# A change to a kernel

A Trainium2 kernel in raw Bass. Each change is traced through the code before it is run; then its result is given, and at the end why.

## The inputs

From the reference program:

~~~python
D_MODEL = 1024
BATCH = 1
SEQ = 512
DEPTH = 1
CHUNK = 64
Q_BLOCK = 128
GLA_HEADS = 4
GLA_DK = 128
GLA_DV = 256
GLA_RANK = 16
GLA_TAU = 16.0
GLA_QK = GLA_HEADS * GLA_DK
GLA_V = GLA_HEADS * GLA_DV
FOX_HEADS = 8
FOX_HD = 128
FOX_W = FOX_HEADS * FOX_HD
N_EXPERTS = 32
TOP_K = 4
D_FF = 1024
SWIGLU_LIMIT = 7.0
SWIGLU_ALPHA = 1.702
MOE_BLOCK = 128
LN_EPS = 1e-5
DEEPNORM_ALPHA = (2 * DEPTH) ** 0.25
DEEPNORM_BETA = (8 * DEPTH) ** -0.25
IN_SPLITS = (GLA_QK, GLA_QK, GLA_V, GLA_RANK, GLA_V, FOX_W, FOX_W, FOX_W, FOX_HEADS, D_MODEL, D_MODEL)
IN_COLS = sum(IN_SPLITS)
kernel_name = "gla_fox_gated_hybrid_moe_deepnorm"
_drawn_inputs = setup_inputs
def setup_inputs(seed: int = 0) -> dict:
    key = jax.random.key(seed)
    ks = jax.random.split(key, 24)
    L, D, E = DEPTH, D_MODEL, N_EXPERTS
    nrm = lambda k, shape: jax.random.normal(k, shape, jnp.float32)
    col_scale = np.ones((IN_COLS,), np.float32)
    off = 2 * GLA_QK
    col_scale[off:off + GLA_V] = DEEPNORM_BETA
    off = 2 * GLA_QK + GLA_V + GLA_RANK + GLA_V + 2 * FOX_W
    col_scale[off:off + FOX_W] = DEEPNORM_BETA
    w_in = nrm(ks[1], (L, D, IN_COLS)) * (D ** -0.5) * jnp.asarray(col_scale)
    return {
        "x": nrm(ks[0], (BATCH, SEQ, D)),
        "ln_in_g": 1.0 + 0.02 * nrm(ks[2], (D,)),
        "ln_in_b": 0.02 * nrm(ks[3], (D,)),
        "w_in": w_in,
        "w_gla_gate_up": nrm(ks[4], (L, GLA_RANK, GLA_QK)) * (GLA_RANK ** -0.5),
        "b_gla_gate": 1.0 + 0.5 * nrm(ks[5], (L, GLA_QK)),
        "g_gla_norm": 1.0 + 0.02 * nrm(ks[6], (L, GLA_DV)),
        "b_forget": 4.0 + 0.5 * nrm(ks[7], (L, FOX_HEADS)),
        "w_gla_proj": nrm(ks[8], (L, GLA_V, D)) * (GLA_V ** -0.5) * DEEPNORM_BETA,
        "w_fox_proj": nrm(ks[9], (L, FOX_W, D)) * (FOX_W ** -0.5) * DEEPNORM_BETA,
        "w_out": nrm(ks[10], (L, D, D)) * (D ** -0.5) * DEEPNORM_BETA,
        "ln_mix_g": 1.0 + 0.02 * nrm(ks[11], (L, D)),
        "ln_mix_b": 0.02 * nrm(ks[12], (L, D)),
        "w_router": nrm(ks[13], (L, D, E)) * (D ** -0.5),
        "b_router": 0.01 * nrm(ks[14], (L, E)),
        "w_gate_up": nrm(ks[15], (L, E, D, 2 * D_FF)) * (D ** -0.5) * DEEPNORM_BETA,
        "b_gate_up": 0.02 * nrm(ks[16], (L, E, 2 * D_FF)),
        "w_down": nrm(ks[17], (L, E, D_FF, D)) * (D_FF ** -0.5) * DEEPNORM_BETA,
        "b_down": 0.02 * nrm(ks[18], (L, E, D)),
        "ln_ffn_g": 1.0 + 0.02 * nrm(ks[19], (L, D)),
        "ln_ffn_b": 0.02 * nrm(ks[20], (L, D)),
    }
def setup_inputs(seed=0):
    import zlib
    import numpy as np
    out = dict(_drawn_inputs(seed))
    spreads = {}
    factors = {'w_gla_gate_up': 4.491,
     'g_gla_norm': 29.232,
     'b_forget': 57.112,
     'b_router': 6.92,
     'b_gate_up': 8.0,
     'b_down': 6.319,
     'ln_ffn_g': 8.042,
     'ln_ffn_b': 8.362,
     'w_fox_proj': 3.687}
    for name, (base, spread) in spreads.items():
        noise = np.random.default_rng([zlib.crc32(name.encode()), seed]).standard_normal(out[name].shape)
        drawn = base * np.exp(spread * noise) if base else spread * noise
        out[name] = __import__('jax').numpy.asarray(drawn.astype(out[name].dtype))
    for name, factor in factors.items():
        out[name] = (out[name] * factor).astype(out[name].dtype)
    return out
~~~

## The kernel

This version passes the check below. Parts that the changes do not touch are left out, as marked.

~~~python
import numpy as np
import concourse.bass as bass
from concourse import mybir
ALU = mybir.AluOpType
ACT = mybir.ActivationFunctionType
F32 = mybir.dt.float32
F32R = mybir.dt.float32r
BF16 = mybir.dt.bfloat16
I32 = mybir.dt.int32
U32 = mybir.dt.uint32
AX_X = mybir.AxisListType.X
P = 128
D = 1024
T = 512
TT = T // P
KT = D // P
# ... lines 17 to 21 left out
FH, FHD = 8, 128
E = 32
TOPK = 4
FF = 1024
# ... lines 26 to 29 left out
OVMAX = 16
# ... lines 31 to 39 left out
CW = 256
CE = KT * CW
RAW, SPL = 4, 3
XRAW, XSPL = 6, 4
HK = KT // 2
# ... lines 45 to 56 left out
NCD = len(DENSE)
# ... lines 58 to 66 left out
GUC, DNC = KT, 4
STEPC = GUC + DNC
# ... lines 69 to 71 left out
LE = E + 2
# ... lines 73 to 75 left out
class Steps:
    def __init__(self, engine, sem, start):
        self.engine, self.sem, self.start, self.used = engine, sem, start, 0
    def link(self, instruction):
        self.used += 1
        instruction.then_inc(self.sem, 1)
        self.engine.wait_ge(self.sem, self.start + self.used)
    def mark(self, instruction):
        self.used += 1
        instruction.then_inc(self.sem, 1)
    def join(self):
        self.engine.wait_ge(self.sem, self.start + self.used)
def build(nc, a, out):
    base = -(-nc.sbuf_base // 128) * 128
    def at(name, kb, shape, dtype=F32):
        return nc.alloc_sbuf_tensor_at(name, shape, dtype, offset=base + int(kb * 1024))
# ... lines 92 to 147 left out
    ltab = at("ltab", 191.125, [P, LE, 2])
    lrows = at("lrows", 191.40625, [P, LE], U32)
# ... lines 150 to 154 left out
    logitsT = at("logitsT", 179, [P, P])
    logits = at("logits", 179.5, [P, TT, E])
    gate_s = at("gate_s", 187, [P, TT])
    gate_r = at("gate_r", 187.125, [P, TT])
# ... lines 159 to 164 stand in the diff
    raw2 = at("raw2", 128, [P, XRAW - RAW, CE])
    whi2 = at("whi2", 96, [P, CE], F32R)
    wlo2 = at("wlo2", 112, [P, CE], F32R)
    slots = at("slots", 124, [P, TT, P], F32R)
# ... lines 169 to 172 left out
    xg = at("xg", 144, [P, D])
    xT_hi = at("xT_hi", 148, [P, KT, P], F32R)
    xT_lo = at("xT_lo", 152, [P, KT, P], F32R)
    gate_t = at("gate_t", 156, [P, FF])
    up_t = at("up_t", 160, [P, FF])
    act_t = at("act_t", 164, [P, FF])
    aT_hi = at("aT_hi", 168, [P, KT, P], F32R)
    y_t = at("y_t", 176, [P, D])
    bgu = at("bgu", 180, [P, 512], F32R)
    aT_lo = at("aT_lo", 184, [P, KT, P], F32R)
    acc = at("acc", 80, [P, TT, D])
# ... lines 184 to 203 left out
    cut = [0]
    def vec(*shape):
        n = int(np.prod(shape))
        view = small[:, cut[0]:cut[0] + n]
        cut[0] += n
        if len(shape) == 1:
            return view
        names = "abc"[:len(shape)]
        return view.rearrange(f"p ({' '.join(names)}) -> p {' '.join(names)}", **dict(zip(names, shape)))
    stats = vec(TT, 12)
    mv = vec(TT, 2)
    rstd = vec(TT)
    decay = vec(GH, NCH)
    fcum = vec(TT, FH)
    lsf = vec(TT, FH)
    lst = vec(TT, FH)
    b_f = vec(FH)
    g_norm = vec(2)
    chunk_sel = vec(2)
# ... lines 223 to 229 stand in the diff
    eps_c = vec(1)
    asum, anmean, asq = vec(TT), vec(TT), vec(TT)
    warm = vec(1)
    ovbase = vec(1)
    gidx = at("gidx", 202.75, [P, 1], U32)
    didx = at("didx", 202.875, [P, 1], U32)
    psA = nc.alloc_psum_tensor("psA", [P, 4, 512], F32)
    psX = nc.alloc_psum_tensor("psX", [P, 4, 512], F32)
    psD, psT = psX[:, 0:2, :], psX[:, 2:4, :]
# ... lines 239 to 241 left out
    acc_dram = nc.dram_tensor("acc_dram", [T, D], F32, kind="Internal").ap()
    bgu_dram = nc.dram_tensor("bgu_dram", [2, E * 2 * FF], F32R, kind="Internal").ap()
    bgu_rows = bgu_dram.rearrange("s (e c) -> s e c", e=E)
    S = nc.alloc_semaphore
# ... lines 246 to 283 left out
    slot_ready, tab_done, tab_ready = S("slot_ready"), S("tab_done"), S("tab_ready")
    xg_in, xt_done, xT_hi_s, xT_lo_s = S("xg_in"), S("xt_done"), S("xT_hi_s"), S("xT_lo_s")
# ... lines 286 to 293 left out
    gu_done, up_ev = S("gu_done"), S("up_ev")
    gate_min, silu_done, act_ready = S("gate_min"), S("silu_done"), S("act_ready")
    aturn_done, aT_hi_s, aT_lo_s = S("aturn_done"), S("aT_hi_s"), S("aT_lo_s")
    y_ready, y_out = S("y_ready"), S("y_out")
    gathers, scatters = S("gathers"), S("scatters")
    bgu_in = S("bgu_in")
    acc_in = [S(f"acc_in{t}") for t in range(TT)]
    acc_out, last_in, last_ready, last_out = S("acc_out"), S("last_in"), S("last_ready"), S("last_out")
    fin_ready, fin_out, over_done = S("fin_ready"), S("fin_out"), S("over_done")
# ... lines 303 to 305 left out
    var_ready, std_ready, gsqrt_done = S("var_ready"), S("std_ready"), S("gsqrt_done")
# ... lines 307 to 332 left out
    def tile_no(i, c):
        return STEPC * (i - 1) + GUC + c
# ... lines 335 to 354 left out
    def _(sp):
        def load_x(t):
            sp.dma_start(xt[:, t, :], x_tiles[t]).then_inc(x_in[t], 16)
        def load_params():
# ... lines 359 to 362 left out
            sp.dma_start(w_up[0:RANK, :], a["w_gla_gate_up"][0]).then_inc(params_in, 16)
            sp.dma_start(w_up[32:33, :], a["b_gla_gate"]).then_inc(params_in, 16)
            sp.dma_start(b_f, bcast(a["b_forget"][0], FH)).then_inc(params_in, 16)
            with nc.allow_non_contiguous_dma(reason="256 gains onto partitions"):
                sp.dma_start(g_norm, a["g_gla_norm"][0].rearrange("(c p) -> p c", p=P)).then_inc(params_in, 16)
            sp.dma_start(w_rt[:], a["w_router"][0].rearrange("(k p) e -> p k e", p=P)).then_inc(params_in, 16)
            sp.dma_start(b_rt[:], bcast(a["b_router"][0], E)).then_inc(params_in, 16)
            sp.dma_start(bias_raw[:], a["b_gate_up"][0].rearrange("e (q c) -> (e q) c", c=512)).then_inc(bias_in, 16)
# ... lines 371 to 373 left out
        for c, (kind, j, source, col) in enumerate(DENSE):
            if c >= RAW:
                o = c - RAW
                sp.wait_ge(hi_ready, o + 1)
                sp.wait_ge(lo_ready, o + 1)
            rows = sources[source].rearrange("(k p) c -> p k c", p=P)
            if kind in WIDE:
                src = rows[:, HK * (j % 2):HK * (j % 2 + 1), col:col + 2 * CW]
                dst = raw[:, c % RAW, :].rearrange("p (k c) -> p k c", k=HK)
            else:
                src = rows[:, :, col:col + CW]
                dst = raw[:, c % RAW, :].rearrange("p (k c) -> p k c", k=KT)
            sp.dma_start(dst, src).then_inc(raw_in[c % RAW], 16)
# ... lines 387 to 391 left out
        def load_gu(e, c, slot):
            sp.dma_start(xraw(slot), w_gu[e, c * P:(c + 1) * P, :]).then_inc(raw_in[slot], 16)
        def load_dn(e, q, slot):
            src = w_dn[e, 2 * q * P:2 * (q + 1) * P, :].rearrange("(p k) c -> p k c", k=2)
            sp.dma_start(xraw(slot).rearrange("p (k c) -> p k c", k=2), src).then_inc(raw_in[slot], 16)
        def after(n):
            sp.wait_ge(lo_ready, NCD + n + 1)
        sp.wait_ge(half_done, 2 * (NPROJ + 4))
        for c in range(2):
            sp.dma_start(pre[:, c, :], w_gu[0, c * P:(c + 1) * P, :]).then_inc(pre_in[c], 16)
        sp.wait_ge(wo_done, 2 * TT - 1)
        load_gu(0, 6, 0)
        load_gu(0, 7, 1)
        sp.wait_ge(wo_done, 2 * TT)
        load_gu(0, 2, 2)
        load_gu(0, 3, 3)
        sp.wait_ge(lg_done, TT)
        load_gu(0, 4, 4)
        load_gu(0, 5, 5)
        def body(i):
            for c in range(STEPC):
                after(tile_no(i, c) - XRAW)
                if c < GUC:
                    load_gu(i, c, tile_slot(c))
                else:
                    load_dn(i - 1, c - GUC, tile_slot(c))
        with sp.Fori(1, E) as i:
            body(i)
        for q in range(DNC):
            after(tile_no(E, q) - XRAW)
            load_dn(E - 1, q, tile_slot(q))
        def finish(n):
            for t in range(TT):
                sp.dma_start(acc[:, t, :], acc_tiles[t]).then_inc(acc_in[t], 16)
            for t in range(TT):
                sp.wait_ge(fin_ready, TT * n + t + 1)
# ... lines 428 to 434 stand in the diff
        with sp.If(count > 0):
            with sp.Fori(0, count) as j:
                e = sp.value_load(ovtab[0:1, bass.ds(j, 1)], min_val=0, max_val=E - 1)
                for c in range(STEPC):
                    after(NMAIN + STEPC * j + c - XRAW)
                    if c < GUC:
                        load_gu(e, c, c % XRAW)
                    else:
# ... lines 443 to 449 stand in the diff
        g.memset(ones[:], 1.0).then_inc(ones_ready, 1)
        g.memset(eps_c, EPS).then_inc(eps_ready, 1)
        g.memset(eps_f, EPS / ALPHA ** 2).then_inc(eps_ready, 1)
        g.memset(w_up[:], 0.0).then_inc(w_up_zero, 1)
        marks = Steps(pool, const_ready, 0)
        for t, v in ((ident, 0.0), (ident_b, 0.0), (suffix, 1.0), (incl, 1.0), (strict, 1.0),
                     (ones_dv, 1.0 / GDV), (negmask, 0.0), (smT, 1.0)):
            marks.mark(g.memset(t[:], v))
# ... lines 458 to 465 left out
        marks.mark(g.iota(tokcode, [[P, TT]], base=-int(BIG), channel_multiplier=1,
                          allow_small_or_imprecise_dtypes=True))
# ... lines 468 to 478 left out
        for r in range(4):
            marks.link(g.affine_select(out=sel[32 * r:32 * (r + 1)].rearrange("p (h c) -> p h c", h=FH),
                                       in_=sel[32 * r:32 * (r + 1)].bitcast(F32).rearrange("p (h c) -> p h c", h=FH),
                                       pattern=[[1, FH], [0, P]], compare_op=ALU.is_equal, fill=0.0,
                                       base=0 if r < 2 else -FH, channel_multiplier=-1))
# ... lines 484 to 496 left out
        for r in range(4):
            pool.wait_ge(blank_ready, r + 1)
            g.affine_select(out=ident4[:], in_=ident4[:], pattern=[[-1, E]], compare_op=ALU.not_equal, fill=1.0,
                            base=-E * r, channel_multiplier=1).then_inc(blank_ready, 1)
# ... lines 501 to 508 left out
        g.iota(ridx[:], [[P, TT]], base=0, channel_multiplier=1).then_inc(ridx_ready, 1)
        g.memset(ltab[:, :, 0], BIG).then_inc(blank_ready, 1)
        g.memset(ltab[:, :, 1], 0.0).then_inc(blank_ready, 1)
# ... lines 512 to 514 left out
        g.dma_start(list_dram.rearrange("(p e) c -> p e c", p=P), ltab[:]).then_inc(list_blank, 16)
# ... lines 516 to 520 left out
        token_bound, list_bound = pool.to_reg(T - 1), pool.to_reg(P * LE - 1)
        def list_tile(t):
            pool.wait_ge(list_rows, t + 1)
            for k in range(TOPK):
                g.indirect_dma_start(list_dram, bass.IndirectOffsetOnAxis(ap=lidx[:, t, k:k + 1], axis=0),
                                     lval[:, t, k, :], None, bounds_check=list_bound, oob_is_err=False).then_inc(list_out, 16)
        def gather(tables, turned):
            if turned is None:
                pool.wait_ge(early_ready, 1)
                pool.wait_ge(lo_ready, NCD + 1)
            else:
                pool.wait_ge(tab_ready, tables)
                pool.wait_ge(xt_done, turned)
            pool.sem_inc(gathers, 1)
            g.indirect_dma_start(xg[:], None, h2_dram, bass.IndirectOffsetOnAxis(ap=gidx[:, 0:1], axis=0),
                                 bounds_check=token_bound, oob_is_err=False).then_inc(xg_in, 16)
        def scatter(i):
            pool.wait_ge(y_ready, i + 1)
            if isinstance(i, int) and i == 0:
                pool.wait_ge(acc_out, 16 * TT)
            else:
                pool.wait_ge(y_out, 16 * i)
            pool.sem_inc(scatters, 1)
            g.indirect_dma_start(acc_dram, bass.IndirectOffsetOnAxis(ap=didx[:, 0:1], axis=0), y_t[:], None,
                                 bounds_check=token_bound, oob_is_err=False, compute_op=ALU.add).then_inc(y_out, 16)
# ... lines 546 to 563 left out
        g.dma_start(ltab[:], list_dram.rearrange("(p e) c -> p e c", p=P)).then_inc(ltab_in, 16)
        pool.wait_ge(routed, 1)
        pool.wait_ge(gu_done, 2)
        g.dma_start(lnffn_g[:], bcast(a["ln_ffn_g"][0])).then_inc(lnffn_in, 16)
        g.dma_start(lnffn_b[:], bcast(a["ln_ffn_b"][0])).then_inc(lnffn_in, 16)
        def add_bias(t, i):
            pool.wait_ge(ridx_ready, 1)
            pool.wait_ge(stage_ready, TT + t + 1)
            pool.wait_ge(y_out, 16 * (i - 1))
            g.indirect_dma_start(acc_dram, bass.IndirectOffsetOnAxis(ap=ridx[:, t:t + 1], axis=0), h2[:, t, :], None,
                                 bounds_check=token_bound, oob_is_err=False, compute_op=ALU.add).then_inc(bias_added, 16)
            pool.wait_ge(bias_added, 16 * (t + 1))
        def body(i, last):
# ... lines 577 to 613 stand in the diff
    @block.scalar
    def _(act):
        s_ = nc.scalar
        seq = Steps(act, act_seq, 0)
        act.dma_start(ln_rows[0:33:32, :], a["ln_in_g"].rearrange("(n c) -> n c", c=512)).then_inc(lnin_in, 16)
# ... lines 619 to 625 left out
            act.wait_ge(h_turned, t + 1)
            ps = psX[:, 2 * (t % 2):2 * (t % 2) + 2, :].rearrange("p b (k c) -> p (b k) c", k=4)
            s_.copy(hT_hi[:, :, t * P:(t + 1) * P], ps).then_inc(hT_hi_s, 1)
        def std(n):
# ... lines 630 to 638 stand in the diff
            chain.link(s_.activation(anmean[:, t:t + 1], asum[:, t:t + 1], ACT.Copy, scale=-1.0 / D))
            chain.link(s_.activation(gate_t[:], acc[:, t, :], ACT.Square, bias=anmean[:, t:t + 1],
                                     accum_out=asq[:, t:t + 1]))
            s_.activation(rstd[:, t:t + 1], asq[:, t:t + 1], ACT.Sqrt, bias=eps_f, scale=1.0 / D).then_inc(std_ready, 1)
        act.wait_ge(eps_ready, 2)
        s_.activation(warm, eps_c, ACT.Sqrt)
        act.wait_ge(lnin_spread, 1)
        s_.copy(lnin_g[:], psA[:, 0:2, :].rearrange("p b c -> p (b c)")).then_inc(lnin_ready, 1)
        s_.copy(lnin_b[:], psA[:, 2:4, :].rearrange("p b c -> p (b c)")).then_inc(lnin_ready, 1)
# ... lines 648 to 661 left out
        def evacuate(c, half):
# ... lines 663 to 667 left out
            if kind in BY_TOKEN:
                if kind == "gv" and half == 0:
                    act.wait_ge(h_out, 16 * TT)
                for t in (2 * half, 2 * half + 1):
                    src = psA[:, t, :]
# ... lines 673 to 679 left out
            else:
                i = 2 * j + half
                src = psA[:, bank, :]
# ... lines 683 to 699 left out
        def hook(s):
# ... lines 701 to 742 left out
            if 0 <= q < ATT_SLOTS:
                for b, (h, t) in enumerate(attention_tiles(q)):
                    act.wait_ge(at_max, 2 * q + b + 1)
                    row = probs[:, b, 0:P * (t + 1)]
# ... lines 747 to 785 left out
        def tile_hi(slot, uses, n, c):
# ... lines 787 to 789 left out
            else:
                act.wait_ge(tile_used, n - XSPL + 1)
# ... lines 792 to 799 left out
        def step_hi(i, c):
            tile_hi(tile_slot(c), tile_uses(i, c), tile_no(i, c), c)
# ... lines 802 to 830 left out
        def turned_hi(done, count, dst, sem):
            act.wait_ge(done, count)
            ps = psT.rearrange("p b (k c) -> p (b k) c", k=4)
            s_.copy(dst[:], ps).then_inc(sem, 1)
        def silu(i):
            act.wait_ge(gate_min, i + 1)
            s_.activation(act_t[:], gate_t[:], ACT.Silu, scale=SLOPE).then_inc(silu_done, 1)
        def y_evac_over(j, free):
            act.wait_ge(tile_used, NMAIN + STEPC * j + STEPC)
# ... lines 840 to 849 stand in the diff
        s_.copy(xT_hi[:], psA[:, 0:2, :].rearrange("p b (k c) -> p (b k) c", k=4)).then_inc(xT_hi_s, 1)
        for c in range(XSPL, GUC):
            tile_hi(c % XRAW, c // XRAW + 1, c, c)
        act.wait_ge(gt_done, 1)
        s_.copy(gT[:], psX[:, 2, 0:P]).then_inc(gT_ready, 1)
        step_hi(1, 0)
        turned_hi(xt_done, 2, xT1_hi, xT_hi_s)
        for c in range(1, XSPL):
            step_hi(1, c)
# ... lines 859 to 875 left out
        def body(i):
            second = isinstance(i, int) and i == 2
            for c in range(XSPL, STEPC):
                step_hi(i, c)
                if second and c == 7:
                    act.wait_ge(acc_out, 16 * TT)
                    stage(0)
                if second and c == 9:
                    stage(1)
            turned_hi(xt_done, i + 2, xT_hi, xT_hi_s)
            silu(i)
            for c in range(XSPL):
                step_hi(i + 1, c)
# ... lines 889 to 909 stand in the diff
                for c in range(GUC, STEPC):
# ... lines 911 to 920 stand in the diff
        seq = Steps(dve, dve_seq, 0)
        def norm_stats(t, row, chain):
            chain.mark(v.bn_stats(stats[:, t, 0:6], row[:, 0:512]))
            chain.link(v.bn_stats(stats[:, t, 6:12], row[:, 512:1024]))
            v.bn_aggr(mv[:, t, :], stats[:, t, :]).then_inc(var_ready, 1)
        def norm_apply(n, t, row, gain, offset, chain):
            dve.wait_ge(std_ready, n + 1)
            chain.link(v.reciprocal(rstd[:, t:t + 1], rstd[:, t:t + 1]))
            chain.link(v.scalar_tensor_tensor(row, row, mv[:, t, 0:1], gain, ALU.subtract, ALU.mult))
            return v.scalar_tensor_tensor(row, row, rstd[:, t:t + 1], offset, ALU.mult, ALU.add)
        def dense_lo(c):
            dve.wait_ge(hi_ready, c + 1)
            v.tensor_tensor(wlo[:, c % SPL, :], raw[:, c % RAW, :], whi[:, c % SPL, :].bitcast(F32),
                            ALU.subtract).then_inc(lo_ready, 1)
        def h_lo(t):
            dve.wait_ge(hT_hi_s, t + 1)
            ps = psX[:, 2 * (t % 2):2 * (t % 2) + 2, :].rearrange("p b (k c) -> p (b k) c", k=4)
            cols = slice(t * P, (t + 1) * P)
            v.tensor_tensor(hT_lo[:, :, cols], ps, hT_hi[:, :, cols].bitcast(F32), ALU.subtract).then_inc(hT_lo_s, 1)
# ... lines 940 to 960 left out
        v.tensor_tensor(sm_lo[:], sm_raw[:], sm_hi[:].bitcast(F32), ALU.subtract).then_inc(small_lo, 1)
        dve.wait_ge(small_hi, 2)
        v.tensor_tensor(bias_lo[:], bias_raw[:], bias_hi[:].bitcast(F32), ALU.subtract).then_inc(small_lo, 1)
        def hook(s):
            if s == 5:
                dve.wait_ge(la_ln, 1)
                v.scalar_tensor_tensor(la[:], psX[:], 0.0, la[:], ALU.min, ALU.subtract).then_inc(la_ready, 1)
            if s in (7, 8):
                for b in range(2):
# ... lines 970 to 972 left out
                    v.tensor_tensor(gk[:, t, :], gk[:, t, :], gtmp[:, b, :], ALU.mult).then_inc(kd_mul, 1)
            if s == 10:
# ... lines 975 to 980 left out
                v.scalar_tensor_tensor(lsf, lsf, 0.0, lst, ALU.min, ALU.subtract).then_inc(lsf_ready, 1)
# ... lines 982 to 1075 left out
        def pre_lo(n):
            dve.wait_ge(hi_ready, NCD + n + 1)
            hi, lo = xsplit(n)
# ... lines 1079 to 1146 left out
        def tile_lo(slot, n, c):
            dve.wait_ge(hi_ready, NCD + n + 1)
            hi, lo = xsplit(c)
            v.tensor_tensor(lo, xraw(slot), hi.bitcast(F32), ALU.subtract).then_inc(lo_ready, 1)
        def step_lo(i, c):
            tile_lo(tile_slot(c), tile_no(i, c), c)
# ... lines 1153 to 1205 left out
        def turned_lo(hi_sem, count, hi, lo, sem):
            dve.wait_ge(hi_sem, count)
            ps = psT.rearrange("p b (k c) -> p (b k) c", k=4)
            v.tensor_tensor(lo[:], ps, hi[:].bitcast(F32), ALU.subtract).then_inc(sem, 1)
        def by_pair(tile):
            return tile.rearrange("t (q k p) -> t q k p", p=P, k=2)
        def swiglu_in(i):
            dve.wait_ge(gu_done, i + 1)
            v.tensor_scalar(by_pair(gate_t), psA[:, 0:2, :].rearrange("t b (q p k) -> t (b q) k p", p=P, k=2), LIMIT,
                            None, ALU.min).then_inc(gate_min, 1)
            v.tensor_scalar(by_pair(up_t), psA[:, 2:4, :].rearrange("t b (q p k) -> t (b q) k p", p=P, k=2), LIMIT,
                            -LIMIT, ALU.min, ALU.max).then_inc(up_ev, 1)
        def swiglu_out(i):
            dve.wait_ge(silu_done, i + 1)
            dve.wait_ge(up_ev, i + 1)
            v.scalar_tensor_tensor(act_t[:], up_t[:], 1.0, act_t[:], ALU.add, ALU.mult).then_inc(act_ready, 1)
# ... lines 1222 to 1245 left out
        def body(i, chain):
            first = isinstance(i, int) and i == 1
            if first:
                slot_rows(bass.ds(i + 2, 1), iota[:, 0:P], slots)
            step_lo(i, XSPL)
            if first:
                turned_lo(aT_hi_s, 1, aT_hi, aT_lo, aT_lo_s)
            for c in range(XSPL + 1, XSPL + 5):
                step_lo(i, c)
                if first and c == XSPL + 2:
                    dve.wait_ge(counts_done, 1)
                    v.tensor_scalar(ovflag[:], psX[0:3 * E, 1, 0:1], ovbase[0:3 * E], None,
                                    ALU.is_gt).then_inc(flag_ready, 1)
                    dve.wait_ge(flag_ready, 1)
                    v.tensor_copy(ovpre[:], ovflag[:]).then_inc(flag_ready, 1)
                if first and c == XSPL + 3:
                    dve.wait_ge(pre_done, 1)
                    v.tensor_copy(ovpre[:], psX[0:3 * E, 1, 1:2]).then_inc(ovhot_ready, 1)
                    dve.wait_ge(ovhot_ready, 1)
                    v.tensor_scalar(ovhot[:], iota[0:3 * E, 0:OVMAX], ovpre[:], ovflag[:], ALU.is_equal,
                                    ALU.mult).then_inc(ovhot_ready, 1)
            if not first:
                dve.wait_ge(y_out, 16 * (i - 1))
                chain.mark(v.tensor_copy(didx[:], lrows[:, bass.ds(i - 1, 1)]))
                chain.mark(v.tensor_copy(queue[:, 0, 1:2], ltab[:, bass.ds(i - 1, 1), 1]))
                dve.wait_ge(xg_in, 16 * (i + 1))
                chain.join()
                v.tensor_copy(gidx[:], lrows[:, bass.ds(i + 2, 1)]).then_inc(tab_ready, 1)
            else:
                shift_queue(chain)
                take_table(i + 2, chain)
                dve.wait_ge(ovlist_done, 1)
                v.tensor_copy(ovtab[:], psX[0:1, 1, 4:4 + 2 * OVMAX + 1]).then_inc(routed, 1)
            for c in range(XSPL + 5, STEPC):
                step_lo(i, c)
            swiglu_in(i)
            turned_lo(xT_hi_s, i + 2, xT_hi, xT_lo, xT_lo_s)
            step_lo(i + 1, 0)
            swiglu_out(i)
            for c in range(1, XSPL):
                step_lo(i + 1, c)
            turned_lo(aT_hi_s, i + 1, aT_hi, aT_lo, aT_lo_s)
        body(1, seq)
        assert seq.used == start + DVE_BODY_LINKS + 1, seq.used - start
# ... lines 1290 to 1332 stand in the diff
            with dve.Fori(0, count) as j:
                chain = Steps(dve, dve_seq, start + (DVE_OV_LINKS + 1) * j)
                e = dve.value_load(ovtab[0:1, bass.ds(j, 1)], min_val=0, max_val=E - 1)
                first = dve.value_load(ovtab[0:1, bass.ds(j + OVMAX, 1)], min_val=P, max_val=3 * P)
                dve.wait_ge(y_out, 16 * (E + j))
                slot_rows(bass.ds(e, 1), iota[:, bass.ds(first, P)], slots)
                dve.wait_ge(tab_done, 5 + j)
                chain.mark(v.tensor_reduce(queue[:, 0, 1:2], psD[:, 0, 2:4], AX_X, ALU.add))
# ... lines 1341 to 1347 stand in the diff
                swiglu_out(E + j)
                for c in range(GUC, STEPC):
                    tile_lo(c % XRAW, NMAIN + STEPC * j + c, c)
                turned_lo(aT_hi_s, E + 1 + j, aT_hi, aT_lo, aT_lo_s)
# ... lines 1352 to 1358 stand in the diff
        mm = nc.tensor.matmul
        def passes(dst, stat, mov, first, last):
            (sh, sl), (mh, ml) = stat, mov
            mm(dst, sh, mh, start=first, stop=False)
            mm(dst, sh, ml, start=False, stop=False)
            return mm(dst, sl, mh, start=False, stop=last)
        def turn(dst, src, done):
            for k in range(KT):
                ins = nc.tensor.transpose(dst[:, k // 4, (k % 4) * P:(k % 4 + 1) * P], src[:, k * P:(k + 1) * P],
# ... lines 1368 to 1371 left out
        for b in range(4):
            row = slice(32 * b, 32 * b + 1)
# ... lines 1374 to 1401 left out
        def chunk_half(c, half):
# ... lines 1403 to 1424 left out
            else:
                dst = psA[:, bank, :]
# ... lines 1427 to 1552 left out
        def turn_h2(t, half):
# ... lines 1554 to 1556 left out
            for k in range(4):
                cols = slice((4 * half + k) * P, (4 * half + k + 1) * P)
# ... lines 1559 to 1581 left out
        def positions(t):
            pe.wait_ge(mem_ready, t + 1)
            dst = psX[:, 1, P + t * E:P + (t + 1) * E]
# ... lines 1585 to 1599 left out
        for t in range(TT):
            if t >= 2:
                pe.wait_ge(wo_evac, 2 * (t - 1))
            for j in range(4):
                hi = wo_high(j).rearrange("p (k c) -> p k c", k=HK)
                lo = raw_lo[:, (NCD + j) % RAW, :].rearrange("p (k c) -> p k c", k=HK)
                dst = psA[:, 2 * (t % 2) + j // 2, :]
# ... lines 1607 to 1643 left out
        def table(x, e):
# ... lines 1645 to 1649 left out
            src = slots1 if isinstance(x, int) and x == 1 else slots
# ... lines 1651 to 1670 left out
        def gate_up(n, c, parts, after_first=False):
            tile_ready(n)
            hi, lo = xsplit(c)
            for b in range(4):
                if after_first and b == 2:
                    pe.wait_ge(up_ev, 1)
                cols = slice(b * 512, (b + 1) * 512)
                ins = passes(psA[:, b, :], (parts[0][:, c, :], parts[1][:, c, :]), (hi[:, cols], lo[:, cols]), c == 0,
                             False)
            ins.then_inc(tile_used, 1)
        def first_tile():
            tile_ready(0)
            hi, lo = xsplit(0)
            pe.wait_ge(xT_hi_s, 1)
            for b in (2, 3, 0, 1):
                if b == 0:
                    pe.wait_ge(xT_lo_s, 1)
                cols = slice(b * 512, (b + 1) * 512)
                mm(psA[:, b, :], xT_hi[:, 0, :], hi[:, cols], start=True, stop=False)
                mm(psA[:, b, :], xT_hi[:, 0, :], lo[:, cols], start=False, stop=False)
            for b in range(4):
                ins = mm(psA[:, b, :], xT_lo[:, 0, :], hi[:, b * 512:(b + 1) * 512], start=False, stop=False)
            ins.then_inc(tile_used, 1)
        def gate_up_bias(i):
            pe.wait_ge(bgu_in, 32 * (i + 1))
            for b in range(4):
# ... lines 1697 to 1710 stand in the diff
            for t in range(TT):
                rows = slice(E * t, E * (t + 1))
                mm(psX[:, t, :], gT[rows, :], bd[rows, 512 * half:512 * (half + 1)], start=True,
                   stop=True).then_inc(stage_done, 1)
        def turn_x(x):
            pe.wait_ge(xg_in, 16 * x)
            turn(psT, xg, xt_done)
        def turn_a(i, x):
            pe.wait_ge(act_ready, i + 1)
            pe.wait_ge(xT_lo_s, x + 1)
            turn(psT, act_t, aturn_done)
        def split_ready(hi_sem, lo_sem, n):
            pe.wait_ge(hi_sem, n)
            pe.wait_ge(lo_sem, n)
        first_tile()
        for c in range(1, GUC):
# ... lines 1727 to 1729 left out
            if c == 4:
                pe.wait_ge(tab_ready, 1)
# ... lines 1732 to 1738 left out
        pe.wait_ge(tab_ready, 2)
        table(2, 2)
        def body(i):
            first = isinstance(i, int) and i == 1
            second = isinstance(i, int) and i == 2
            split_ready(xT_hi_s, xT_lo_s, i + 1)
            if first:
                pe.wait_ge(gate_min, 1)
            else:
                pe.wait_ge(up_ev, i)
            for c in range(GUC):
                gate_up(tile_no(i, c), c, (xT1_hi, xT1_lo) if first else (xT_hi, xT_lo), first and c == 0)
                if first:
                    if c == 2:
                        turn_a(0, 1)
                    if c == 4:
                        overflow_counts()
                    if c == 5:
                        overflow_ranks()
                if c == GUC - 2:
                    if first:
                        overflow_list()
                        pe.wait_ge(tab_ready, i + 2)
                        table(i + 2, bass.ds(i + 2, 1))
                if second and c == 3:
                    pe.wait_ge(bd_in, 64)
                    pe.wait_ge(tab_ready, 4)
                    pe.wait_ge(y_ready, 1)
                    split_ready(aT_hi_s, aT_lo_s, 2)
                    gate_bias(0)
                if second and c == 5:
                    pe.wait_ge(stage_ready, TT)
                    gate_bias(1)
            gate_up_bias(i)
            if second:
                pe.wait_ge(stage_ready, 2 * TT)
            split_ready(aT_hi_s, aT_lo_s, i)
            turn_x(i + 1)
            if first:
                pe.wait_ge(tab_ready, i + 3)
                pe.wait_ge(routed, 1)
            else:
                pe.wait_ge(y_ready, i - 1)
            for q in range(DNC):
                down(tile_no(i, GUC + q), GUC + q, q)
# ... lines 1784 to 1807 stand in the diff
    block.__exit__(None, None, None)
_INS = ['x', 'ln_in_g', 'ln_in_b', 'w_in', 'w_gla_gate_up', 'b_gla_gate', 'g_gla_norm', 'b_forget', 'w_gla_proj',
        'w_fox_proj', 'w_out', 'ln_mix_g', 'ln_mix_b', 'w_router', 'b_router', 'w_gate_up', 'b_gate_up', 'w_down',
        'b_down', 'ln_ffn_g', 'ln_ffn_b']
# ... lines 1812 to 1825 left out
~~~

## The check

Each version is built for the chip and then run in the instruction-level simulator with its race detector on. The run must end, and the outputs must be finite and agree with the reference within bounds. A version can fail by a data race, a semaphore race, a deadlock, NaN or inf, wrong values, a read of memory that it has not written, or a refusal by the build. The simulator fills memory that was never written with NaN and refuses most reads of bytes that still belong to an earlier tile.

## Change 1, to the kernel above

~~~diff
--- before.py
+++ after.py
@@ -159,6 +159,7 @@
     ovtab = at("ovtab", 107.5, [1, 2 * OVMAX + 1], I32)
     gT = at("gT", 107, [P, P])
     bd = at("bd", 108, [P, D])
+    row_t = at("row_t", 108, [P, D])
     ridx = at("ridx", 191.78125, [P, TT], U32)
     lnffn_g = at("lnffn_g", 120, [P, D])
     lnffn_b = at("lnffn_b", 172, [P, D])
@@ -223,7 +224,7 @@
     smax, snmax, ssum, srec = vec(2), vec(2), vec(2), vec(2)
     tokcode = vec(TT)
     lsum, lmean = vec(12), vec(2)
-    lstd = vec(1)
+    lstd = vec(2)
     eps_f = vec(1)
     queue = vec(4, 2)
     ovexp = vec(1)
@@ -428,7 +429,7 @@
                 sp.dma_start(out_tiles[t], acc[:, t, :]).then_inc(fin_out, 16)
             if n == 1:
                 sp.wait_ge(fin_out, 16 * TT * 2)
-        sp.wait_ge(y_out, 16 * (E - 1))
+        sp.wait_ge(y_out, 16 * (E - 2))
         finish(0)
         sp.wait_ge(routed, 1)
         count = sp.value_load(ovtab[0:1, 2 * OVMAX:2 * OVMAX + 1], min_val=0, max_val=OVMAX)
@@ -443,7 +444,7 @@
                         load_dn(e, c - GUC, c % XRAW)
             sp.wait_ge(over_done, 1)
             finish(1)
-        sp.wait_ge(last_out, 16)
+        sp.wait_ge(last_out, 32)
     @block.gpsimd
     def _(pool):
         g = nc.gpsimd
@@ -577,37 +578,45 @@
             if not last:
                 pool.wait_ge(gu_done, i + 1)
                 load_bgu(i + 1)
-                gather(i + 3, i + 2)
+                if not isinstance(i, int) or i < E - 2:
+                    gather(i + 3, i + 2)
             if isinstance(i, int) and 3 <= i < 3 + TT:
                 add_bias(i - 3, i)
             scatter(i - 1)
         for i in range(1, 3 + TT):
             body(i, False)
-        with pool.Fori(3 + TT, E - 1) as i:
+        with pool.Fori(3 + TT, E - 2) as i:
             body(i, False)
+        body(E - 2, False)
         pool.drain()
+        for t in range(TT):
+            pool.wait_ge(acc_in[t], 16)
         body(E - 1, True)
-        pool.wait_ge(tab_ready, E + 3)
+        pool.wait_ge(tab_ready, E + 2)
         pool.wait_ge(y_out, 16 * (E - 1))
         pool.wait_ge(xt_done, E)
-        pool.sem_inc(gathers, 1)
-        g.indirect_dma_start(xg[:], None, acc_dram, bass.IndirectOffsetOnAxis(ap=didx[:, 0:1], axis=0),
-                             bounds_check=token_bound, oob_is_err=False).then_inc(last_in, 16)
+        for e, dst in ((E - 2, row_t), (E - 1, xg)):
+            g.indirect_dma_start(dst[:], None, acc_dram, bass.IndirectOffsetOnAxis(ap=lrows[:, e:e + 1], axis=0),
+                                 bounds_check=token_bound, oob_is_err=False).then_inc(last_in, 16)
         count = pool.value_load(ovtab[0:1, 2 * OVMAX:2 * OVMAX + 1], min_val=0, max_val=OVMAX)
+        pool.wait_ge(last_ready, 1)
+        pool.wait_ge(fin_out, 16 * TT)
+        g.indirect_dma_start(out[0], bass.IndirectOffsetOnAxis(ap=lrows[:, E - 2:E - 1], axis=0), row_t[:], None,
+                             bounds_check=token_bound, oob_is_err=False).then_inc(last_out, 16)
         with pool.If(count > 0):
-            pool.wait_ge(last_ready, 1)
-            pool.wait_ge(fin_out, 16 * TT)
+            pool.wait_ge(last_ready, 2)
+            pool.wait_ge(last_out, 16)
             scatter(E - 1)
             with pool.Fori(0, count) as j:
                 e = pool.value_load(ovtab[0:1, bass.ds(j, 1)], min_val=0, max_val=E - 1)
-                gather(E + 4 + j, E + 1 + j)
+                gather(E + 4 + j, E + j)
                 load_bgu(e)
                 scatter(E + j)
             pool.wait_ge(over_done, 1)
             g.iota(didx[:], [[0, 1]], base=T, channel_multiplier=0).then_inc(none_left, 1)
             pool.wait_ge(none_left, 1)
-        pool.wait_ge(last_ready, 1)
-        pool.wait_ge(fin_out, 16 * TT)
+        pool.wait_ge(last_ready, 2)
+        pool.wait_ge(last_out, 16)
         pool.sem_inc(scatters, 1)
         g.indirect_dma_start(out[0], bass.IndirectOffsetOnAxis(ap=didx[:, 0:1], axis=0), up_t[:], None,
                              bounds_check=token_bound, oob_is_err=False).then_inc(last_out, 16)
@@ -630,9 +639,9 @@
             act.wait_ge(var_ready, n + 1)
             t = n % TT
             s_.activation(rstd[:, t:t + 1], mv[:, t, 1:2], ACT.Sqrt, bias=eps_c).then_inc(std_ready, 1)
-        def final_std(n, t):
-            act.wait_ge(var_ready, n + 1)
-            s_.activation(rstd[:, t:t + 1], mv[:, t, 1:2], ACT.Sqrt, bias=eps_f).then_inc(std_ready, 1)
+        def row_std(n):
+            act.wait_ge(var_ready, 2 * TT + n + 1)
+            s_.activation(lstd[:, n:n + 1], lmean[:, 1:2], ACT.Sqrt, bias=eps_f).then_inc(std_ready, 1)
         def final_stats(t, loaded, chain):
             act.wait_ge(acc_in[t], loaded)
             chain.link(s_.activation(gate_t[:], acc[:, t, :], ACT.Copy, accum_out=asum[:, t:t + 1]))
@@ -840,10 +849,10 @@
             act.wait_ge(tab_ready, free)
             s_.activation(y_t[:], psD.rearrange("p b c -> p (b c)"), ACT.Copy,
                           scale=queue[:, 0, 1:2]).then_inc(y_ready, 1)
-        def y_evac(i, free):
+        def y_evac(i, free, src=psD):
             act.wait_ge(tile_used, down_used(i))
             act.wait_ge(tab_ready, free)
-            s_.activation(y_t[:], psD.rearrange("p b c -> p (b c)"), ACT.Copy,
+            s_.activation(y_t[:], src.rearrange("p b c -> p (b c)"), ACT.Copy,
                           scale=queue[:, 0, 1:2]).then_inc(y_ready, 1)
         act.wait_ge(xt_done, 1)
         act.wait_ge(lo_ready, NCD + 2)
@@ -889,21 +898,28 @@
             y_evac(i - 1, i + 3)
             turned_hi(aturn_done, i + 1, aT_hi, aT_hi_s)
         body(2)
-        with act.Fori(3, E) as i:
+        with act.Fori(3, E - 1) as i:
             body(i)
+        for c in range(XSPL, STEPC):
+            step_hi(E - 1, c)
+        silu(E - 1)
+        step_hi(E, 0)
+        step_hi(E, 1)
+        turned_hi(aturn_done, E, xT_hi, aT_hi_s)
+        step_hi(E, 2)
+        y_evac(E - 2, E + 2)
+        step_hi(E, 3)
         fin = Steps(act, afin_seq, 0)
-        final_std(2 * TT, 0)
-        final_std(2 * TT + 1, 1)
-        final_stats(2, 16, fin)
-        final_stats(3, 16, fin)
-        act.wait_ge(var_ready, 2 * TT + 3)
-        s_.activation(lstd, lmean[:, 1:2], ACT.Sqrt, bias=eps_f).then_inc(std_ready, 1)
-        y_evac(E - 1, E + 3)
+        for t in range(TT):
+            final_stats(t, 16, fin)
+        row_std(0)
+        row_std(1)
+        y_evac(E - 1, E + 3, psA[:, 0:2, :])
         act.wait_ge(routed, 1)
         count = act.value_load(ovtab[0:1, 2 * OVMAX:2 * OVMAX + 1], min_val=0, max_val=OVMAX)
         with act.If(count > 0):
             with act.Fori(0, count) as j:
-                turned_hi(xt_done, E + 2 + j, xT_hi, xT_hi_s)
+                turned_hi(xt_done, E + 1 + j, xT_hi, xT_hi_s)
                 for c in range(GUC):
                     tile_hi(c % XRAW, NMAIN // XRAW + BODY_USES * j + c // XRAW + 1, NMAIN + STEPC * j + c, c)
                 silu(E + j)
@@ -911,10 +927,8 @@
                     tile_hi(c % XRAW, NMAIN // XRAW + BODY_USES * j + c // XRAW + 1, NMAIN + STEPC * j + c, c)
                 turned_hi(aturn_done, E + 1 + j, aT_hi, aT_hi_s)
                 y_evac_over(j, E + 4 + j)
-            final_std(2 * TT + 3, 0)
-            final_std(2 * TT + 4, 1)
-            final_stats(2, 32, fin)
-            final_stats(3, 32, fin)
+            for t in range(TT):
+                final_stats(t, 32, fin)
     @block.vector
     def _(dve):
         v = nc.vector
@@ -1290,43 +1304,57 @@
         dve.wait_ge(ltab_in, 16)
         seq.link(v.tensor_copy(lrows[:], ltab[:, :, 0]))
         start = seq.used
-        with dve.Fori(2, E) as i:
+        with dve.Fori(2, E - 1) as i:
             chain = Steps(dve, dve_seq, start + DVE_LOOP_LINKS * (i - 2))
             body(i, chain)
             body_used = chain.used
         assert body_used == DVE_LOOP_LINKS, body_used
-        seq.used = start + body_used * (E - 2)
-        dve.wait_ge(y_out, 16 * (E - 1))
-        seq.mark(v.tensor_copy(didx[:], lrows[:, E - 1:E]))
+        seq.used = start + body_used * (E - 3)
+        for c in range(XSPL, XSPL + 5):
+            step_lo(E - 1, c)
+        dve.wait_ge(y_out, 16 * (E - 2))
+        v.tensor_copy(queue[:, 0, 1:2], ltab[:, E - 2, 1:2]).then_inc(tab_ready, 1)
+        dve.wait_ge(tab_ready, E + 2)
+        seq.mark(v.tensor_copy(didx[:], lrows[:, E - 2:E - 1]))
         seq.join()
-        v.tensor_copy(queue[:, 0, 1:2], ltab[:, E - 1, 1:2]).then_inc(tab_ready, 1)
-        def final_norm(first, base, fin):
-            for t in range(2):
-                dve.wait_ge(acc_in[t], first)
-                norm_stats(t, acc[:, t, :], fin)
+        step_lo(E - 1, STEPC - 3)
+        step_lo(E - 1, STEPC - 2)
+        swiglu_in(E - 1)
+        step_lo(E - 1, STEPC - 1)
+        swiglu_out(E - 1)
+        step_lo(E, 0)
+        turned_lo(aT_hi_s, E, xT_hi, xT_lo, aT_lo_s)
+        for c in range(1, XSPL):
+            step_lo(E, c)
+        def final_norm(base, fin):
             for t in range(TT):
                 row = acc[:, t, :]
                 dve.wait_ge(std_ready, base + t + 1)
                 fin.link(v.reciprocal(rstd[:, t:t + 1], rstd[:, t:t + 1]))
-                if t < 2:
-                    fin.link(v.scalar_tensor_tensor(row, row, mv[:, t, 0:1], lnffn_g[:], ALU.subtract, ALU.mult))
-                else:
-                    fin.link(v.scalar_tensor_tensor(row, row, anmean[:, t:t + 1], lnffn_g[:], ALU.add, ALU.mult))
+                fin.link(v.scalar_tensor_tensor(row, row, anmean[:, t:t + 1], lnffn_g[:], ALU.add, ALU.mult))
                 v.scalar_tensor_tensor(row, row, rstd[:, t:t + 1], lnffn_b[:], ALU.mult, ALU.add).then_inc(fin_ready, 1)
+        def row_norm(n, row, fin):
+            fin.mark(v.bn_stats(lsum[:, 0:6], row[:, 0:512]))
+            fin.link(v.bn_stats(lsum[:, 6:12], row[:, 512:1024]))
+            v.bn_aggr(lmean, lsum).then_inc(var_ready, 1)
+            dve.wait_ge(std_ready, 3 * TT + n + 1)
+            fin.link(v.reciprocal(lstd[:, n:n + 1], lstd[:, n:n + 1]))
+            fin.link(v.scalar_tensor_tensor(row, row, lmean[:, 0:1], lnffn_g[:], ALU.subtract, ALU.mult))
+            v.scalar_tensor_tensor(row, row, lstd[:, n:n + 1], lnffn_b[:], ALU.mult, ALU.add).then_inc(last_ready, 1)
         dve.wait_ge(lnffn_in, 32)
         fin = Steps(dve, fin_seq, 0)
-        final_norm(16, 2 * TT, fin)
-        dve.wait_ge(last_in, 16)
+        final_norm(2 * TT, fin)
+        dve.wait_ge(last_in, 32)
+        row_norm(0, row_t[:], fin)
+        dve.wait_ge(y_out, 16 * (E - 1))
+        seq.mark(v.tensor_copy(didx[:], lrows[:, E - 1:E]))
+        dve.wait_ge(y_ready, E - 1)
+        seq.join()
+        v.tensor_copy(queue[:, 0, 1:2], ltab[:, E - 1, 1:2]).then_inc(tab_ready, 1)
         dve.wait_ge(tile_used, down_used(E - 1))
-        row = up_t[:]
-        fin.link(v.scalar_tensor_tensor(row, psD.rearrange("p b c -> p (b c)"), queue[:, 0, 1:2], xg[:], ALU.mult, ALU.add))
-        fin.mark(v.bn_stats(lsum[:, 0:6], row[:, 0:512]))
-        fin.link(v.bn_stats(lsum[:, 6:12], row[:, 512:1024]))
-        v.bn_aggr(lmean, lsum).then_inc(var_ready, 1)
-        dve.wait_ge(std_ready, 3 * TT + 1)
-        fin.link(v.reciprocal(lstd, lstd))
-        fin.link(v.scalar_tensor_tensor(row, row, lmean[:, 0:1], lnffn_g[:], ALU.subtract, ALU.mult))
-        v.scalar_tensor_tensor(row, row, lstd, lnffn_b[:], ALU.mult, ALU.add).then_inc(last_ready, 1)
+        fin.link(v.scalar_tensor_tensor(up_t[:], psA[:, 0:2, :].rearrange("p b c -> p (b c)"), ltab[:, E - 1, 1:2], xg[:],
+                                        ALU.mult, ALU.add))
+        row_norm(1, up_t[:], fin)
         start = seq.used
         count = dve.value_load(ovtab[0:1, 2 * OVMAX:2 * OVMAX + 1], min_val=0, max_val=OVMAX)
         with dve.If(count > 0):
@@ -1341,7 +1369,7 @@
                 chain.link(v.tensor_copy(queue[:, 0, 0:1], psD[:, 0, 0:1]))
                 v.tensor_scalar(didx[:], queue[:, 0, 0:1], BIG, None, ALU.add)
                 v.tensor_scalar(gidx[:], psD[:, 0, 0:1], BIG, None, ALU.add).then_inc(tab_ready, 1)
-                turned_lo(xT_hi_s, E + 2 + j, xT_hi, xT_lo, xT_lo_s)
+                turned_lo(xT_hi_s, E + 1 + j, xT_hi, xT_lo, xT_lo_s)
                 for c in range(GUC):
                     tile_lo(c % XRAW, NMAIN + STEPC * j + c, c)
                 swiglu_in(E + j)
@@ -1352,7 +1380,7 @@
                 dve.wait_ge(y_out, 16 * (E + j + 1))
                 ov_used = chain.used
             dve.sem_inc(over_done, 1)
-            final_norm(32, 3 * TT + 1, fin)
+            final_norm(3 * TT + 2, fin)
         assert ov_used == DVE_OV_LINKS + 1, ov_used
     @block.tensor
     def _(pe):
@@ -1697,14 +1725,14 @@
                 rows = slice(32 * b, 32 * b + 2)
                 ins = mm(psA[:, b, :], ones_r[rows, :], bgu[rows, :], start=False, stop=True)
             ins.then_inc(gu_done, 1)
-        def down(n, c, q):
+        def down(n, c, q, dst=psD, parts=(aT_hi, aT_lo)):
             tile_ready(n)
             hi, lo = xsplit(c)
             for kk in range(2):
                 k = 2 * q + kk
                 for b in range(2):
                     cols = slice(kk * D + b * 512, kk * D + (b + 1) * 512)
-                    ins = passes(psD[:, b, :], (aT_hi[:, k, :], aT_lo[:, k, :]), (hi[:, cols], lo[:, cols]), k == 0,
+                    ins = passes(dst[:, b, :], (parts[0][:, k, :], parts[1][:, k, :]), (hi[:, cols], lo[:, cols]), k == 0,
                                  k == KT - 1)
             ins.then_inc(tile_used, 1)
         def gate_bias(half):
@@ -1784,24 +1812,35 @@
             turn_a(i, i + 1)
         body(1)
         body(2)
-        with pe.Fori(3, E) as i:
+        with pe.Fori(3, E - 1) as i:
             body(i)
+        split_ready(xT_hi_s, xT_lo_s, E)
+        pe.wait_ge(up_ev, E - 1)
+        for c in range(GUC):
+            gate_up(tile_no(E - 1, c), c, (xT_hi, xT_lo))
+        gate_up_bias(E - 1)
+        split_ready(aT_hi_s, aT_lo_s, E - 1)
+        pe.wait_ge(y_ready, E - 2)
+        for q in range(DNC):
+            if q == DNC - 1:
+                turn_a(E - 1, E - 1)
+            down(tile_no(E - 1, GUC + q), GUC + q, q)
         split_ready(aT_hi_s, aT_lo_s, E)
-        pe.wait_ge(y_ready, E - 1)
+        pe.wait_ge(up_ev, E)
         for q in range(DNC):
-            down(tile_no(E, q), q, q)
+            down(tile_no(E, q), q, q, psA[:, 0:2, :], (xT_hi, xT_lo))
         count = pe.value_load(ovtab[0:1, 2 * OVMAX:2 * OVMAX + 1], min_val=0, max_val=OVMAX)
         with pe.If(count > 0):
             with pe.Fori(0, count) as j:
                 e = pe.value_load(ovtab[0:1, bass.ds(j, 1)], min_val=0, max_val=E - 1)
                 pe.wait_ge(y_ready, E + j)
                 table(4 + j, bass.ds(e, 1))
-                turn_x(E + 1 + j)
-                split_ready(xT_hi_s, xT_lo_s, E + 2 + j)
+                turn_x(E + j)
+                split_ready(xT_hi_s, xT_lo_s, E + 1 + j)
                 for c in range(GUC):
                     gate_up(NMAIN + STEPC * j + c, c, (xT_hi, xT_lo))
                 gate_up_bias(E + j)
-                turn_a(E + j, E + 1 + j)
+                turn_a(E + j, E + j)
                 split_ready(aT_hi_s, aT_lo_s, E + 1 + j)
                 for q in range(DNC):
                     down(NMAIN + STEPC * j + GUC + q, GUC + q, q)
~~~

### Trace

1. Hunks in order.
- a. New `row_t` [P, D] fp32 at 108 KiB, the bytes of `bd`.
- b. `lstd` grows to 2 columns.
- c. SP: `finish(0)` waits `y_out >= 16*(E-2)`; the end waits `last_out >= 32`.
- d. Pool: gather skipped at i = E-2; `body(E-2)` peeled; `acc_in[t]` waits; two gathers from `acc_dram` into `row_t` and `xg` on `last_in`; an extra scatter of `row_t` to `out` on `last_out`; overflow counts shift.
- e. ACT: `row_std(n)` replaces `final_std`.
- f. `y_evac` takes `src`.
- g. ACT: step 31 peeled; `turned_hi` writes `xT_hi`; `final_stats` for all four tiles; last evacuation from psA banks 0-1.
- h. ACT overflow: four `final_stats`.
- i. DVE: step 31 peeled; `final_norm` without bn stats; `row_norm` twice; `queue`, `didx` and `tab_ready` moved.
- j. DVE overflow counts.
- k. `down` takes `dst` and `parts`.
- l. PE: step 31 peeled; `turn_a` before the last down tile; final down into psA from `xT_hi`/`xT_lo`.

2. Semaphore counts, E = 32.
- `tab_ready`: Pool's `gather(i+3, ...)` matches the increment of DVE body i, so body 30 leaves 33. The `queue` copy of expert 30 gives 34, that of expert 31 gives 35. ACT waits 34 and 35, Pool waits 34, overflow waits 36+j. These agree.
- `xt_done`: PE body i turns x(i+1); `turned_hi(xt_done, i+2)` gives 32 after body 30. Pool waits 32; overflow turns give 33+j, as ACT waits.
- `xg_in`: DVE body i waits `16*(i+1)`. Body 30 needs 496, which the gather in Pool body 29 supplies. The gather of body 30 is gone, so overflow trip j reaches 16*(32+j), equal to `turn_x(E + j)`.
- `std_ready`: 8, then 9 to 12 from `final_stats`, 13 and 14 from `row_std`. `row_norm` waits 13 and 14, and the overflow base is 14. `var_ready` goes 8, 9, 10 against waits 9 and 10.
- `last_in` waits for 32, both gathers in full. `last_out >= 16` follows `row_t`'s scatter alone, since the later scatter is issued after that wait.

3. Can the peeled step deadlock? Tiles of step 31 are numbered `tile_no(31, c)` = 368+c; tile n's use is increment n+1 of `tile_used`.
- ACT `step_hi(31, 11)` (n = 379) waits `tile_used >= 376`, the last gate-up tile. `silu(31)` then needs `gate_min`.
- DVE runs `step_lo` 9 and 10, then `swiglu_in(31)`, which needs `gu_done >= 32`. PE's `gate_up_bias` needs `bgu_in`, loaded in Pool body 30 after `gu_done >= 31`.
- ACT `step_hi(32, 0)` and `(32, 1)` wait `tile_used` 377 and 378: down q = 0 and 1, issued before `turn_a`.
- `turn_a(31, 31)` waits `act_ready >= 32`. `swiglu_out(31)` follows `step_lo(31, 11)`, whose hi half precedes `silu`.
- `step_hi(32, 3)` waits 380, down q = 3, which follows the turn.
Every wait points to earlier work, so the chain completes.

4. DVE waits `y_out >= 16*30` before writing `queue` and `didx`. That count needs scatter(29), which Pool body 30 issues after `y_ready >= 30` from ACT body 30. The old readers of `didx` and `queue` are therefore finished. Does `scatter(30)` see the new `didx`? It waits `y_ready >= 31`. `y_evac(30)` waits on `tab_ready >= 34`, which is now incremented before the `didx` copy. It also waits for down q = 3 of step 31. That down needs `lo_ready` from `step_lo(31, 11)`, which DVE issues after `seq.join()` on the `didx` copy. That join closes it.

5. `xT_hi`/`xT_lo` reused for the turned activations. Their last readers are the gate-up matmuls of expert 31. ACT's copy waits `aturn_done >= 32` from a later PE instruction. The Trainium skill, "PSUM — Partial Sum Buffer", says matmuls start and complete in program order, and a PE transpose is a matmul. psT's earlier readers are covered by `split_ready(xT…, E)` and `split_ready(aT…, E-1)`. psT (banks 2-3 of psX) and psD (banks 0-1) are different banks, so ACT reading one while PE writes the other does not collide.

6. Final down into psA banks 0-1. The earlier readers are the two `tensor_scalar` of `swiglu_in(31)`. `pe.wait_ge(up_ev, E)` covers banks 2-3 directly. The reader of banks 0-1 is covered through `gate_min`, `silu`, `act_ready` and `turn_a`. The first matmul has `start` at k = 0 in each bank, so the stale bits are cleared.

7. Who reads psA banks 0-1 afterwards? DVE's `scalar_tensor_tensor(up_t, psA…)` and ACT's `y_evac(E-1, E+3, psA…)`. Two engines on one bank collide even as readers. ACT issues `row_std(1)` first, and it waits `var_ready >= 10`, from the `bn_aggr` of `row_norm(1)`, after the linked psA read. The two reads are ordered. Only one tensor input is in PSUM. The scalar `ltab[:, 31, 1:2]` is an SBUF fp32 pointer.

8. `y_t` rewrite by `y_evac(31)`: `tab_ready >= 35` follows DVE's `y_out >= 16*31`, so scatter(30) has read it. The `queue` rewrite waits `y_ready >= 31`, after its reader.

9. `acc_dram` in `finish(0)`. SP reads after scatters 0 to 29. Pool now waits on every `acc_in[t]` before `scatter(30)`, so the load sees neither half of that scatter. The bias adds end on `bias_added` before the later scatters that `y_out` counts. The gathers wait `y_out >= 16*31` and only read. Tokens of expert 30 get correct rows through `row_t`. Tokens of expert 31 get theirs through `xg` plus the final product, written after `last_out >= 16`, so they override rows shared by both experts. The `row_t` scatter follows `fin_out >= 64`.

10. `row_t` first use. Its bytes were `bd`, read by `gate_bias` in PE body 2, long before `xt_done >= 32`. Does a gather with skipped out-of-range indices leave rows unwritten under the new name, then read by `bn_stats`? Blank `ltab` entries hold `BIG`, and with `oob_is_err=False` those rows get no data from `acc_dram`. The bytes hold `bd`'s finite values, written earlier, and those rows are dropped again by the bounds check of the scatter. Whether the simulator still counts skipped rows as `bd`'s is not stated in the Trainium skill. Any other tensor at 108 to 112 KiB lies in lines left out; `wlo2` starts at 112.

11. `gate_t` as scratch for four `final_stats`. ACT writes it after `silu(31)` and `y_evac(30)`; `aturn_done` orders the `silu` read. In overflow, DVE's next write comes after the `xT_hi_s` increments, later on ACT. The `rstd` and `anmean` rewrites in round two wait `acc_in >= 32`, after `over_done`.

12. Overflow writes to `out`. `finish(1)` stores after `over_done`; Pool waited `last_out >= 16` before `scatter(31)`, so the `row_t` scatter lands first. The gather into `xg` follows `last_ready >= 2`, after DVE's read. `lsum` and `lmean` reuse in `row_norm(1)` follows `std_ready >= 13` and the linked chain. PE's `table` write to psD waits `y_ready >= 32`.

13. Counts agree, no cycle appears, and each new access has an ordering wait. The riskiest access is the partly filled `row_t` over `bd`'s bytes, which the gather writes under its own name before `last_in >= 32`. Next is the shared psA read, closed by `var_ready >= 2*TT+2`. The forecast is a pass.

Verdict before the run: it passes the check (chance of passing: 62 in 100).

### Result

The version passed the check. It also gave the right result on a Trainium2 chip.

## Why change 1 passed

A near version failed with a data race:

~~~text
RaceCondition: Single-core race (core 0)
WRITE(acc_dram) without proper synchronization with prior op READ(acc_dram) that updates acc_in0 to 16, but this WRITE only waited on acc_in0 >= 0. Both are SDMA packets (numbered per (queue, engine) ring, over the whole run, in the order their producers registered them): prior is packets on HWDGE queue of SP (qSPDynamicHW) engines 0,1,2,3,4,5,6,7,8,9,10,11,12,13,14,15 (#441 on engine 0); current is packet #173 on SWDGE queue 0 (qPoolDynamic) engine 0: different DMA queues, and nothing but a waited semaphore orders packets across queues. Remedy: wait the earlier DMA's semaphore before issuing  [cut]
[cut]
~~~

From that version to this one:

~~~diff
--- before.py
+++ after.py
@@ -590,4 +590,6 @@
         body(E - 2, False)
         pool.drain()
+        for t in range(TT):
+            pool.wait_ge(acc_in[t], 16)
         body(E - 1, True)
         pool.wait_ge(tab_ready, E + 2)
~~~

The change moves SP's `finish(0)` one expert earlier. It now waits `y_out >= 16 * (E - 2)` = 480, which is scatters 0 to 29, and then loads `acc_dram` into `acc` on `acc_in[t]`. Before, it waited for 496, so scatter(30) had landed ahead of the load. Now scatter(30), issued in Pool's `body(E - 1, True)`, is an accumulating write to `acc_dram` that could be in flight beside that load.

The lines that keep it right stand before that body: `for t in range(TT): pool.wait_ge(acc_in[t], 16)`. Each semaphore carries one DMA at that point, so 16 means the tile has landed.

The near version lacks these two lines. Its message names a WRITE of `acc_dram` on the Pool queue against SP's READ that updates `acc_in0` to 16, with the write having waited only for `acc_in0 >= 0`. The write is scatter(30), the first `acc_dram` write that `y_out >= 480` does not cover; the later scatters stand behind `fin_out >= 16 * TT`, which follows the load. The message states the rule: only a waited semaphore orders packets across queues. The Trainium skill, "DMA: Bandwidth & Descriptors", agrees that a dependent DMA must wait on the earlier one's completion semaphore.

Without the wait, rows of expert 30's tokens could load half updated. The `row_t` scatter likely overwrites those rows in `out`, so harm on a chip is uncertain (not run).

The trace in hindsight. The forecast was right. Step 9 decided it, by finding Pool's `acc_in[t]` waits ahead of `scatter(30)`. Step 13 ranked `row_t` over `bd` as the riskiest access, while the near version's race lies at the `acc_dram` load of step 9. The pass settles step 10's doubt: the simulator accepted the reads of `row_t`. Step 2's starting values of 8 for `std_ready` and `var_ready` were inferred from the waits. Step 4's tile waits rested on `tile_ready` and `down_used`, and step 9 on the names behind `acc_tiles`; all of these are left out. Step 10 could not see other tensors at 108 to 112 KiB.

To carry over. When a DMA load of a DRAM buffer is moved earlier by lowering its wait count, list every later write to that buffer from another queue and check that its issuing engine first waits for the load's full completion count, or for something that follows it, as `fin_out` does here.
